# A change to a kernel

A Trainium2 kernel in Tile. Each change is traced through the code before it is run; then its result is given, and at the end why.

## The inputs

From the reference program:

~~~python
D_MODEL = 1024
BATCH = 1
SEQ = 256
DEPTH = 2
GRID_W = 64
CTX_LEN = 256
N_EVEN = (DEPTH + 1) // 2
N_ODD = DEPTH // 2
C_HYENA = D_MODEL // 2
C_NA = D_MODEL - C_HYENA
NA_HEAD_DIM = 32
NA_HEADS = C_NA // NA_HEAD_DIM
NA_WIN_R = 8
NA_WIN_C = 16
NA_QB = 16
NA_BAND = NA_QB + NA_WIN_C
HYENA_ORDER = 2
HYENA_SHORT = 3
HYENA_EMB = 33
HYENA_BANDS = (HYENA_EMB - 1) // 2
HYENA_FILTER_HID = 64
HYENA_FAST_DECAY = 0.3
HYENA_SLOW_DECAY = 1.5
HYENA_TARGET = 1e-2
F_GROUPS = 4
D_FF = 2816
N_EXPERTS = 8
TOP_K = 2
D_FF_EXPERT = 3584
N_MOD = 6
EPS = 1e-6
NEG_INF = -1e30
N_MIXERS = 2
N_RET = (DEPTH + 1) // 2
N_S5 = DEPTH // 2
RET_HEADS = 4
RET_DK = D_MODEL // RET_HEADS
RET_DV = 2 * RET_DK
RET_QK = RET_HEADS * RET_DK
RET_V = RET_HEADS * RET_DV
RET_PROJ = 2 * RET_QK + 2 * RET_V
RET_CHUNK = 128
ROPE_BASE = 10000.0
S5_GROUP = 16
S5_GROUPS = D_MODEL // S5_GROUP
S5_STATE = 64
DT_MIN = 1e-3
DT_MAX = 1e-1
CONV_W = 3
_drawn_inputs = setup_inputs
def setup_inputs(seed=0):
    out = dict(first_inputs(seed))
    for name, value in second_inputs(seed + 1).items():
        if name != "x":
            out[name + "_2"] = value
    return out
def setup_inputs(seed=0):
    import zlib
    import numpy as np
    out = dict(_drawn_inputs(seed))
    spreads = {}
    factors = {'hy_f_b1': 2.96,
     'hy_f_b2': 3.605,
     'na_rpb': 4.767,
     's5_lam_re_2': 64.0,
     's5_log_dt_2': 120.672,
     's5_b_re_2': 192.016,
     's5_b_im_2': 23.382,
     's5_c_re_2': 172.856,
     's5_c_im_2': 25.269,
     'ffn_conv_b_2': 5.171,
     'final_norm_g_2': 22.693,
     'hy_f_freq': 3.258,
     's5_lam_im_2': 5.511,
     'hy_short_b': 2.702,
     'b_router': 2.708}
    for name, (base, spread) in spreads.items():
        noise = np.random.default_rng([zlib.crc32(name.encode()), seed]).standard_normal(out[name].shape)
        drawn = base * np.exp(spread * noise) if base else spread * noise
        out[name] = __import__('jax').numpy.asarray(drawn.astype(out[name].dtype))
    for name, factor in factors.items():
        out[name] = (out[name] * factor).astype(out[name].dtype)
    return out
~~~

## The kernel

This version passes the check below. Parts that the changes do not touch are left out, as marked.

~~~python
import math
from contextlib import ExitStack, contextmanager
import heapq
import numpy as np
import concourse.bass as bass
import concourse.tile as tile
from concourse import mybir
F32 = mybir.dt.float32
F32R = mybir.dt.float32r
I32 = mybir.dt.int32
AF = mybir.ActivationFunctionType
OP = mybir.AluOpType
AX = mybir.AxisListType
# ... lines 14 to 16 left out
L = 256
D = 1024
# ... lines 19 to 21 left out
NE = 8
# ... lines 23 to 30 left out
def constants():
# ... lines 32 to 34 left out
    sel = np.zeros((128, 2), f)
# ... lines 36 to 69 left out
    half = np.arange(128, dtype=f)
# ... lines 71 to 112 left out
        return np.stack([w.reshape(8, 128, n, 128).transpose(2, 1, 0, 3) for w in (w1, w3)], axis=2)
# ... lines 114 to 148 left out
class Buf:
    def __init__(self, sch, pool, shape, dt, name, tag, bufs, psum):
        self.sch, self.pool, self.shape, self.dt = sch, pool, list(shape), dt
        self.name, self.tag, self.bufs, self.psum = name, tag, bufs, psum
        self.real = None
        self.log = []
        self.done = 0.0
    def get(self):
        if self.real is None:
            self.real = self.pool.tile(self.shape, self.dt, name=self.name, tag=self.tag, bufs=self.bufs)
        return self.real
class View:
    def __init__(self, buf, chain, p, ix, dtype):
        self.buf, self.chain, self.p, self.ix, self.dtype = buf, chain, p, ix, dtype
# ... lines 163 to 172 left out
    def __getitem__(self, key):
        key = key if isinstance(key, tuple) else (key,)
        k0 = key[0]
        lo, hi, st = k0.indices(self.p[1] - self.p[0])
        return self._next(lambda v: v[key], (self.p[0] + lo, self.p[0] + hi), self.ix[key[1:]])
    def bitcast(self, dt):
        return self._next(lambda v: v.bitcast(dt), dtype=dt)
    def fold(self, *shape):
        cur = list(self.ix.shape)
        a, b = "abcd"[:len(cur)], "wxyz"[:len(shape)]
        def f(v):
            if len(cur) > 1:
                v = v.rearrange(f"p {' '.join(a)} -> p ({' '.join(a)})")
            if len(shape) > 1:
                v = v.rearrange(f"p ({' '.join(b)}) -> p {' '.join(b)}", **dict(zip(b, shape)))
            return v
        return self._next(f, ix=self.ix.reshape(shape))
    def bcast(self, *shape):
        return self._next(lambda v: v.to_broadcast([int(v.shape[0])] + list(shape)),
                          ix=np.broadcast_to(self.ix, shape))
    def rev(self):
        def f(v):
            p, q = [list(x) for x in v.ap]
            return bass.AP(tensor=v.tensor, offset=v.offset + (q[1] - 1) * q[0], ap=[p, [-q[0], q[1]]])
# ... lines 197 to 202 left out
class Pool:
    def __init__(self, sch, pool, bufs, psum=False):
        self.sch, self.pool, self.bufs, self.psum = sch, pool, bufs, psum
    def tile(self, shape, dt, name, tag=None, bufs=None):
        b = Buf(self.sch, self.pool, shape, dt, name, tag or name, bufs or self.bufs, self.psum)
        n = 1
        for s in shape[1:]:
            n *= s
        v = View(b, (), (0, shape[0]), np.arange(n, dtype=np.int32).reshape(shape[1:]), dt)
        if self.sch.direct:
            b.get()
        return v
# ... lines 215 to 218 left out
class Queue:
    def __init__(self, sch, eng, obj):
        self.sch, self.eng, self.obj = sch, eng, obj
# ... lines 222 to 225 left out
class Sched:
    XLAT = 0.08
    def __init__(self, tc):
        self.tc, nc = tc, tc.nc
        self.direct = False
        self.ops = []
        self.V = Queue(self, "DVE", nc.vector)
        self.A = Queue(self, "ACT", nc.scalar)
        self.G = Queue(self, "POOL", nc.gpsimd)
        self.T = Queue(self, "PE", nc.tensor)
        self.Q = Queue(self, "SP", nc.sync)
        self.table = None
    def pool(self, pool, bufs, psum=False):
        return Pool(self, pool, bufs, psum)
    def cost(self, q, m, args, kw):
# ... lines 241 to 243 left out
        if m == "dma_start":
            big = max((v for v in args if isinstance(v, View)), key=lambda v: v.ix.size, default=None)
# ... lines 246 to 281 left out
        op.fn = lambda: getattr(obj, m)(*[_real(a) for a in args], **{k: _real(v) for k, v in kw.items()})
# ... lines 283 to 286 left out
    def matmuls(self, calls):
        mm = self.tc.nc.tensor.matmul
        def run():
            for o, a, b, st, sp in calls:
                mm(_real(o), _real(a), _real(b), start=st, stop=sp, skip_group_check=True)
        if self.direct:
            run()
            return
        op = Op()
        op.eng, op.func, op.fn = "PE", None, run
        op.cost, op.lat = sum(self.cost(self.T, "matmul", c[:3], {})[0] for c in calls), 0.1
        self.add(op, [c[1] for c in calls] + [c[2] for c in calls], [c[0] for c in calls])
    def add(self, op, ins, outs):
        op.idx = len(self.ops)
        deps = {}
        op.bufs = []
# ... lines 303 to 322 left out
    def flush(self):
# ... lines 324 to 334 left out
        first = {}
# ... lines 336 to 342 left out
        live = {}
        for k, bs in tagq.items():
            free[k] = [0.0] * bs[0].bufs
        held = set()
# ... lines 347 to 350 left out
        pos = {b: i for k, bs in tagq.items() for i, b in enumerate(bs)}
# ... lines 352 to 356 left out
        order = []
# ... lines 358 to 377 left out
        while count < n:
            best = None
            for e in engs:
# ... lines 381 to 385 left out
                for idx, o in sorted(q)[:40]:
                    st, k = slot_time(o)
# ... lines 388 to 397 left out
            if best is None:
                stuck = [(o.idx, o.eng) for e in engs for _, o in avail[e]][:5]
                raise RuntimeError(f"scheduler stuck at {count}/{n}: {stuck} "
# ... lines 401 to 405 left out
            for b in need(o):
# ... lines 407 to 409 left out
                held.add(b)
                wake.append(k)
            c = o.cost
            if o.eng == "ACT" and o.func is not None and o.func != table:
# ... lines 414 to 417 left out
            order.append(o)
            count += 1
            done = o.end + o.lat
            for b in o.bufs:
                rem[b] -= 1
                b.done = max(b.done, done)
                if rem[b] == 0 and b in first:
                    k = (id(b.pool), b.tag)
                    free[k].append(b.done)
                    wake.append(k)
# ... lines 428 to 438 left out
        with self.tc.manual_schedule():
            for o in order:
                o.fn()
        for o in ops:
            for b in o.bufs:
                b.log = []
                b.done = 0.0
        self.ops = []
class Split:
    def __init__(self, hi, lo):
        self.hi, self.lo = hi, lo
# ... lines 450 to 467 stand in the diff
        p = stack.enter_context(self.tc.tile_pool(name=name, bufs=bufs, **kw))
        return self.S.pool(p, bufs, space == PSUM)
    @contextmanager
    def segment(self, name, psum, wh=3, pools=()):
        with ExitStack() as st:
# ... lines 473 to 478 stand in the diff
            yield [self.pool(st, f"{name}_{i}", b) for i, b in enumerate(pools)]
            self.S.flush()
            if n:
                self.rings.pop()
    def ps(self, tag="mm"):
        return self.psum.tile([128, 512], F32, name="ps_" + tag, tag=tag, bufs=self.banks[tag])
    def mg(self, out, pairs, chunk=99, first=True, last=True):
        n = len(pairs)
        calls = [(out, a, b, first and i == 0, last and i == n - 1) for i, (a, b) in enumerate(pairs)]
        for i in range(0, n, chunk):
            self.S.matmuls(calls[i:i + chunk])
    def load(self, pool, name, shape, dt=F32, src=None, tag=None):
        t = pool.tile(shape, dt, name="k_" + name, tag=tag)
        self.Q.dma_start(t, self.I[name] if src is None else src)
        return t
    def weights(self, src):
        order = [p for p, n in self.rings for _ in range(n)]
        p = order[self.turn % len(order)]
        self.turn += 1
        w = p.tile([128, 2048], F32, name="w", tag="w")
        shape = [int(s) for s in src.shape[1:]]
        v = w[:, :full(shape)].fold(*shape)
        self.Q.dma_start(v, src)
        return v
    def split_weights(self, src, parts=2):
        w = self.weights(src)
        shape = [int(s) for s in src.shape[1:]]
        h = self.wh.tile([128, 2048], F32R, name="wh", tag="wh")[:, :full(shape)].fold(*shape)
        lo = self.wh.tile([128, 2048], F32R, name="wl", tag="wl")[:, :full(shape)].fold(*shape)
        step = -(-shape[0] // parts)
        for i in range(0, shape[0], step):
            s = slice(i, min(shape[0], i + step))
            self.A.activation(h[:, s], w[:, s], AF.Copy)
            self.V.tensor_sub(lo[:, s], w[:, s], h[:, s].bitcast(F32))
        return Split(h, lo)
    def start(self):
        c = self.const
        self.ones = c.tile([128, 128], F32, name="ones")
        self.V.memset(self.ones, 1.0)
# ... lines 518 to 523 left out
    def load_x(self):
        I, c = self.I, self.const
        self.ident = self.load(c, "ident", [128, 128])
        self.xT = c.tile([128, 8, L], F32, name="xT")
        self.Q.dma_start(self.xT, I["x"])
        self.normg = self.load(c, "norm_g", [128, 6, 8])
# ... lines 530 to 535 left out
    def ada_first(self, p):
        sel = self.load(p, "sel", [128, 2])
# ... lines 538 to 557 left out
        for _ in range(n):
# ... lines 559 to 582 left out
        ps = self.ps()
# ... lines 584 to 603 left out
    def norm_mod(self, h, layer, part, g):
        self.ada_until(layer, part + 2)
        m = self.mods[layer]
        a = self.scale_cols(m, part + 1, g, "modA")
        return self.modulate(h, self.xT, a, m[:, 8 * part:8 * part + 8])
# ... lines 609 to 615 left out
    def fm(self, ps, w, x, ks, cols, k0=0, first=True, last=True):
        pairs = []
        for k in ks:
            wh, wl = w.hi[:, k - k0, cols], w.lo[:, k - k0, cols]
            pairs += [(wh, x.hi[:, k]), (wh, x.lo[:, k]), (wl, x.hi[:, k])]
        self.mg(ps, pairs, 6, first, last)
    def tm(self, ps, w, x, cols):
# ... lines 623 to 627 left out
    def residual(self, m, ps, layer, part):
        g = self.mods[layer][:, 8 * part + m:8 * part + m + 1]
        self.V.scalar_tensor_tensor(self.xT[:, m], ps, g, self.xT[:, m], op0=OP.mult, op1=OP.add)
# ... lines 631 to 655 left out
        V = self.V
# ... lines 657 to 662 left out
    def filters(self, p, x8, x8b, dp):
        V, A = self.V, self.A
        I = self.I
# ... lines 666 to 668 left out
        w1 = self.load(p, "f_w1", [33, 64])
        w2 = self.load(p, "f_w2", [64, 64])
        fv = self.load(p, "f_v", [64, 4])
        w3 = x8()[0:64]
# ... lines 673 to 682 left out
        cur = feats
        for j, w in enumerate((w1, w2)):
# ... lines 685 to 691 left out
            cur = ft[0:64, 3 + j]
            A.activation(cur, arg, AF.Sin)
        self.K = []
        for o in range(2):
            sd = x8b().fold(2, 2, 512)
            S, Df = sd[:, 0], sd[:, 1]
# ... lines 698 to 732 left out
    def long_conv(self, P, tp, u, o):
        K = self.K[o]
        for i in range(2):
            U = []
            for part in range(2):
                ps = self.ps("hy")
                f0 = (part * 2 + i) * 128
# ... lines 740 to 747 left out
    def mixer(self):
        I, V, A = self.I, self.V, self.A
        with ExitStack() as st:
# ... lines 751 to 753 left out
            with self.segment("win", dict(mm=4, hy=3, tp=1), wh=2, pools=(1, 3)) as (p, pb):
# ... lines 755 to 763 left out
                tok = [p.tile([128, 2, 512], F32, name=f"tok{j}") for j in range(2)]
# ... lines 765 to 782 left out
                            pt = self.ps("tp")
# ... lines 784 to 805 left out
                kk, vv = x8("kk").fold(4, 512), x8("vv").fold(4, 512)
# ... lines 807 to 833 left out
    def attention(self, p, pb, qT, kk, vv, cat):
        V, A, G = self.V, self.A, self.G
        mask = self.load(p, "mask", [128, 2, L])
        qz = []
        for i in range(2):
            t = p.tile([128, 4, L], F32, name=f"qz{i}")
            G.memset(t, 0.0)
            qz.append(t)
        for hc4 in range(4):
            q = qz[hc4 % 2]
            for r in range(4):
                s = slice(32 * r, 32 * r + 32)
                A.activation(q[s, r], qT[s, hc4], AF.Copy)
            bias = []
            for c in range(2):
                bt = pb.tile([128, 4, L], F32, name="bias")
                bias.append(bt)
                o = 2048 * hc4 + 128 * c
                self.Q.dma_start(bt, self.Rd.raw(lambda v, o=o: bass.AP(
                    tensor=v.tensor, offset=v.offset + o, ap=[[1, 128], [512, 4], [1, L]])))
                G.tensor_tensor(bt, bt, mask[:, c:c + 1].bcast(4, L), OP.add)
            pv = self.ps("pv")
            for r in range(4):
                hd = 4 * hc4 + r
                pt = pb.tile([128, 4, L], F32, name="pt")
                for c in range(2):
                    ps = self.ps("sc")
                    self.mg(ps, [(q[:, r, c * 128:c * 128 + 128], kk[:, hc4])])
                    V.tensor_add(ps[:, :L], ps[:, :L], bias[c][:, r])
                    nm = pb.tile([128, 4], F32, name="nm", bufs=4)
                    V.tensor_reduce(nm[:, 0:1], ps, AX.X, OP.max, negate=True)
                    pr = pb.tile([128, 512], F32, name="pr", bufs=4)
                    A.activation(pr, ps, AF.Exp, bias=nm[:, 0:1], accum_out=nm[:, 1:2])
                    V.reciprocal(nm[:, 2:3], nm[:, 1:2])
                    V.tensor_scalar(pr, pr, nm[:, 2:3], None, op0=OP.mult)
                    pt_ps = self.ps("pt")
                    for kc in range(4):
                        self.T.transpose(pt_ps[:, kc * 128:kc * 128 + 128], pr[:, kc * 128:kc * 128 + 128],
                                         self.ident)
                    A.activation(pt[:, :, c * 128:c * 128 + 128], pt_ps.fold(4, 128), AF.Copy)
                self.mg(pv[32 * r:32 * r + 32, :L],
                        [(vv[:, kc, hd * 32:hd * 32 + 32], pt[:, kc]) for kc in range(4)])
            self.put(cat, 4 + hc4, pv[:, :L].rev())
    def ffn(self):
        I = self.I
        with self.segment("ffn", dict(mm=8), wh=3, pools=(1, 3)) as (p, pb):
            h = self.norm_mod(self.hilo(p, 8, "h"), 0, 3, self.normg[:, 1])
            g = self.hilo(p, 22, "g")
            def up(m, a, b):
                s = pb.tile([128, L], F32, name="s")
                self.A.activation(s, a, AF.Silu)
                self.V.tensor_mul(s, s, b)
                self.put(g, m, s)
            self.dense_pair(I["ffn_up"], h, up, fill=self.ada)
            self.ada_until(0, 6)
# ... lines 889 to 895 stand in the diff
            X = p.tile([128, 2, 4, 512], F32, name="fA")
            y = self.hilo(p, 8, "fy")
            for g in range(4):
                for tck in range(2):
                    ps = self.ps()
                    self.mg(ps, [(h[:, 2 * g + k, tck * 128:tck * 128 + 128], cs[:, k]) for k in range(2)])
                    if tck:
                        self.V.tensor_copy(X[:, tck, g], ps)
                    else:
                        self.A.activation(X[:, tck, g], ps, AF.Copy)
            for g in range(4):
                for k in range(2):
                    ps = self.ps()
                    self.mg(ps[:, :L], [(X[:, tck, g, part * 256 + k * 128:part * 256 + k * 128 + 128],
                                         cl[:, tck, part * 256:part * 256 + 256])
                                        for part in range(2) for tck in range(2)])
                    self.put(y, 2 * g + k, ps[:, :L])
            self.ada_until(1, 3)
            self.dense(I["w_four"], y, 8, lambda m, ps: self.residual(m, ps, 1, 2), fill=self.ada)
# ... lines 915 to 1128 stand in the diff
            self.V.scalar_tensor_tensor(self.xT[:, k], self.xT[:, k], self.normg[:, 4, k:k + 1], r,
                                        op0=OP.mult, op1=OP.mult)
    def retention(self):
        I, V, A, G = self.I, self.V, self.A, self.G
        with self.segment("ret", dict(mm=4, st=1, o=2, tp=1), wh=2, pools=(1, 2)) as (p, po):
            self.final1()
            sn = p.tile([128, L], F32, name="sn")
            cn = p.tile([128, L], F32, name="cn")
            posi = p.tile([128, L], I32, name="posi")
            self.Q.dma_start(posi, I["pos"].to_broadcast([128, L]))
            invf = self.load(p, "invf", [128, 1])
            ang = p.tile([128, L], F32, name="ang")
            V.tensor_copy(ang, posi)
            V.tensor_scalar(ang, ang, invf, None, op0=OP.mult)
# ... lines 1143 to 1146 left out
            A.activation(cn, tmp, AF.Sin, scale=-1.0, bias=self.halfpi)
            dret = self.load(p, "dret", [128, 2, 4, L])
            qk = [p.tile([128, 8, L], F32, name=f"rqk{j}") for j in range(2)]
            v = p.tile([128, 2, 4, 512], F32, name="rv")
            sg = p.tile([128, 16, L], F32, name="rsg")
            h2 = p.tile([128, 16, L], F32R, name="h", tag="x")
            h = self.norm_mod(Split(h2[:, 0:8], h2[:, 8:16]), 2, 0, None)
            for j in range(2):
                for t in range(4):
                    w = self.split_weights(I["ret_in"][4 * j + t])
                    raw = po.tile([128, 2, L], F32, name="rraw")
                    for m in range(2):
                        ps = self.ps()
                        self.fm(ps[:, :L], w, h, range(8), slice(128 * m, 128 * m + 128))
                        A.activation(raw[:, m], ps[:, :L], AF.Copy, scale=1.0 if j == 0 else 1.0 / 16)
                    d = qk[j][:, 2 * t:2 * t + 2]
                    t1 = po.tile([128, 2, L], F32, name="rt1")
                    V.tensor_mul(d, raw, cn.fold(1, L).bcast(2, L))
                    G.tensor_mul(t1, raw, sn.fold(1, L).bcast(2, L))
                    V.tensor_sub(d[:, 0], d[:, 0], t1[:, 1])
                    V.tensor_add(d[:, 1], d[:, 1], t1[:, 0])
            for t in range(8):
                w = self.split_weights(I["ret_in"][8 + t])
                ps = self.ps()
                for c in range(2):
                    self.tm(ps[:, c * L:c * L + L], w, h, slice(c * 128, c * 128 + 128))
                A.activation(v[:, :, t // 2, (t % 2) * L:(t % 2) * L + L], ps.fold(2, L), AF.Copy)
            q, k = qk
            st = {}
# ... lines 1176 to 1183 left out
            for hd in range(4):
                st = po.tile([128, 2, L], F32, name="rst")
                for mc in range(2):
                    n0 = 128 * mc
                    ps = self.ps("st")
# ... lines 1189 to 1191 left out
                for t in range(2):
# ... lines 1193 to 1203 left out
                    pt = self.ps("tp")
# ... lines 1205 to 1207 left out
                    gg = sg[d]
# ... lines 1209 to 1213 left out
    def conv_ffn(self, l, fill=None):
        layer = 2 + l
        V, A = self.V, self.A
        with self.segment("conv", dict(mm=8), wh=3, pools=(1, 3)) as (p, pb):
# ... lines 1218 to 1221 left out
            def up(m, val, gate):
# ... lines 1223 to 1233 left out
    def s5_params(self, p):
        I, V, A = self.I, self.V, self.A
        T = lambda n: p.tile([128, 32], F32, name=n)
        slots = self.load(p, "slots", [128, L])
# ... lines 1238 to 1252 left out
        A.activation(sh, th, AF.Sin, scale=0.5)
# ... lines 1254 to 1272 left out
        V.tensor_scalar(phh, phh, 1536.0, None, op0=OP.add)
# ... lines 1274 to 1278 left out
        def fill(n=1):
            for s in range(self.s5_at, min(32, self.s5_at + n)):
                X = self.small.tile([128, L], F32, name="fzA", tag="z")
# ... lines 1282 to 1289 left out
    def s5(self):
        I, V, A, G = self.I, self.V, self.A, self.G
        mag, fz = self.s5mag, self.s5f
        fr, fi = self.s5fri
        with self.segment("s5", dict(mm=4, bu=2, y=2), wh=2, pools=(1, 2)) as (p, pw):
# ... lines 1295 to 1307 left out
            for hf in range(2):
                s_ = slice(64 * hf, 64 * hf + 64)
# ... lines 1310 to 1318 left out
            for c in range(8):
# ... lines 1320 to 1322 left out
                for s4 in range(4):
# ... lines 1324 to 1329 left out
                    for r in range(2):
                        self.mg(ps[:, r * L:r * L + L], [(bw[:, r, s4], u[:, c])])
                    pv = ps.fold(2, L)
                    sb, cb_ = sc[:, 0:1].bcast(2, L), sc[:, 1:2].bcast(2, L)
                    a1 = pw.tile([128, 2, L], F32, name="a15")
                    b1 = pw.tile([128, 2, L], F32, name="b15")
                    V.tensor_mul(a1, pv, cb_)
                    V.tensor_mul(b1, pv, sb)
                    w = pw.tile([128, 2, L], F32, name="w5")
                    G.tensor_add(w[:, 0], a1[:, 0], b1[:, 1])
                    G.tensor_sub(w[:, 1], a1[:, 1], b1[:, 0])
                    mg = mag[:, s:s + 1].bcast(L)
                    for r in range(2):
                        V.tensor_tensor_scan(w[:, r], mg, w[:, r], 0.0, OP.mult, OP.add)
                    a2 = pw.tile([128, 2, L], F32, name="a25")
                    b2 = pw.tile([128, 2, L], F32, name="b25")
                    V.tensor_mul(a2, w, cb_)
                    G.tensor_mul(b2, w, sb)
                    self.mg(py[32 * s4:32 * s4 + 32, :L],
                            [(CC[:, ci, s], rhs) for ci, rhs in ((0, a2[:, 0]), (1, b2[:, 1]), (2, b2[:, 0]),
                                                                (2, a2[:, 1]))])
                yy = pw.tile([128, L], F32, name="y5")
                V.scalar_tensor_tensor(yy, u[:, c], dsk[:, c:c + 1], py[:, :L], op0=OP.mult, op1=OP.add)
                A.activation(yy, yy, AF.Gelu_apprx_tanh)
                self.put(gy, c, yy)
            def glu(m, a, b):
                s = pw.tile([128, L], F32, name="glus", tag="y5")
                A.activation(s, b, AF.Sigmoid)
                V.tensor_mul(s, s, a)
                self.residual(m, s, 3, 2)
            self.ada_until(3, 3)
            self.dense_pair(I["s5_glu"], gy, glu)
    def block2(self):
        with ExitStack() as st:
            p = self.pool(st, "s5k", 1)
# ... lines 1365 to 1367 left out
                fill(1)
            if self.upto > 6:
                self.conv_ffn(0, both)
            fill(32)
            if self.upto > 7:
                self.s5()
    def finish(self):
        with self.segment("fin", dict(mm=2), wh=0) as _:
            if self.upto >= 10:
                r = self.rstd(self.xT)
                for k in range(8):
                    self.V.scalar_tensor_tensor(self.xT[:, k], self.xT[:, k], self.normg[:, 5, k:k + 1], r,
# ... lines 1380 to 1388 stand in the diff
            if self.upto > 8:
                self.conv_ffn(1)
            self.finish()
def kernel(**inputs):
    import concourse.bacc as bacc
    from concourse.bass_utils import run_bass_kernel_spmd
    nc = bacc.Bacc("TRN2", target_bir_lowering=False, num_devices=1)
    arrays, aps = {}, {}
    for n, v in list(layouts(inputs).items()) + list(constants().items()):
        arrays["in_" + n] = v
        aps[n] = nc.dram_tensor("in_" + n, v.shape, mybir.dt.from_np(v.dtype), kind="ExternalInput").ap()
    out = nc.dram_tensor("out_0", (128, 8, L), F32, kind="ExternalOutput").ap()
# ... lines 1401 to 1404 left out
    return np.ascontiguousarray(y.transpose(2, 1, 0).reshape(1, L, D))
~~~

## The check

Each version is built for the chip and then run in the instruction-level simulator with its race detector on. The run must end, and the outputs must be finite and agree with the reference within bounds. A version can fail by a data race, a semaphore race, a deadlock, NaN or inf, wrong values, a read of memory that it has not written, or a refusal by the build. The simulator fills memory that was never written with NaN and refuses most reads of bytes that still belong to an earlier tile. Tile gives a tile its slot at its first write; tiles of one tag take their slots in the order in which the code first writes them, while other ready work may be reordered; a deadlock over slots is found when the kernel is built.

## Change 1, to the kernel above

~~~diff
--- before.py
+++ after.py
@@ -450,18 +450,18 @@
 def full(shape):
     return int(np.prod(shape))
 class Net:
-    def __init__(self, tc, I, out, upto=99, group=2, extra=None):
+    def __init__(self, tc, I, out, upto=99, extra=None):
         self.tc, self.nc, self.I, self.out = tc, tc.nc, I, out
-        self.upto, self.group = upto, group
-        self.extra = dict(ffn=3, four=4, moe=6, ret=0, conv=0)
+        self.upto = upto
+        self.extra = dict(ffn=3, four=0, spec=7, ret=0, conv=0)
         self.extra.update(extra or {})
         self.S = Sched(tc)
         self.V, self.A, self.G, self.T, self.Q = self.S.V, self.S.A, self.S.G, self.S.T, self.S.Q
         self.stack = ExitStack()
         self.const = self.pool(self.stack, "const", 1)
-        self.small = self.pool(self.stack, "small", 2)
         self.rings = [(self.pool(self.stack, "ring", 4), 4)]
         self.turn = 0
+        self.lag, self.early = 3, 1
         self.ada_at = 8
     def pool(self, stack, name, bufs, space=None):
         kw = {} if space is None else {"space": space}
@@ -473,6 +473,7 @@
             n = self.extra.get(name, 0)
             if n:
                 self.rings.append((self.pool(st, "ring_" + name, n), n))
+            self.small = self.pool(st, "small_" + name, 2)
             self.wh = self.pool(st, "wh_" + name, wh) if wh else None
             self.psum = self.pool(st, "psum_" + name, 1, PSUM)
             self.banks = psum
@@ -889,7 +890,7 @@
             self.dense(I["ffn_dn"], g, 22, lambda m, ps: self.residual(m, ps, 0, 5), fill=self.ada)
     def fourier(self):
         I = self.I
-        with self.segment("four", dict(mm=8), wh=3, pools=(1,)) as (p,):
+        with self.segment("four", dict(mm=8), wh=2, pools=(1,)) as (p,):
             cs = self.load(p, "cs", [128, 2, 512])
             cl = self.load(p, "cl", [128, 2, 512])
             h = self.norm_mod(p.tile([128, 8, L], F32, name="h"), 1, 0, self.normg[:, 2])
@@ -915,214 +916,256 @@
     def moe(self):
         nc, I, tc, V, A = self.nc, self.I, self.tc, self.V, self.A
         engs = (ET.PE, ET.Activation, ET.DVE)
+        order = []
+        for t in range(28 + self.lag):
+            if t < 28:
+                order.append((2 * (t // 7), t % 7))
+            if t >= self.lag:
+                order.append((2 * ((t - self.lag) // 7) + 1, (t - self.lag) % 7))
+        first = {e: order.index((e, 0)) for e in range(NE)}
+        last = {e: order.index((e, 6)) for e in range(NE)}
+        def fetch(e, s):
+            up = [[self.weights(I[n][e, s, j]) for j in range(2)] for n in ("moe_w1", "moe_w3")]
+            return up, [self.weights(I["moe_w2"][e, s, j]) for j in range(2)]
         with ExitStack() as st:
             p = self.pool(st, "mo", 1)
+            pl = self.pool(st, "lane", 3)
             slots = self.load(p, "slots", [128, L])
-            tok = p.tile([128, 2, 2, D], F32R, name="tok")
-            sel = p.tile([128, 2, NE], F32, name="selm")
-            pos = p.tile([128, 2, NE], F32, name="posm")
-            gate = p.tile([128, 2, NE], F32, name="gatem")
+            self.mo = mo = dict(slots=slots, tok=p.tile([128, 2, 2, D], F32R, name="tok"),
+                                sel=p.tile([128, 2, NE], F32, name="selm"), pos=p.tile([128, 2, NE], F32, name="posm"),
+                                gate=p.tile([128, 2, NE], F32, name="gatem"))
             cnt = p.tile([1, NE], I32, name="cnt")
+            ex = {}
             with self.segment("mor", dict(mm=6, tp=2), wh=0, pools=(1,)) as (pr,):
-                tri = self.load(pr, "tri", [128, 128])
-                wr = self.load(pr, "w_rout", [128, 8, NE])
-                br = pr.tile([128, NE], F32, name="br")
-                self.Q.dma_start(br, I["b_rout"].to_broadcast([128, NE]))
-                h = self.norm_mod(pr.tile([128, 8, L], F32, name="h"), 1, 3, self.normg[:, 3])
-                lg = pr.tile([128, 2, NE], F32, name="lg")
-                for t in range(2):
-                    ps = self.ps()
-                    self.mg(ps[:, :NE], [(h[:, k, t * 128:t * 128 + 128], wr[:, k]) for k in range(8)], 1)
-                    V.tensor_add(lg[:, t], ps[:, :NE], br)
-                for t in range(2):
-                    for q in range(2):
-                        ps = self.ps("tp")
-                        for c in range(4):
-                            self.T.transpose(ps[:, c * 128:c * 128 + 128],
-                                             h[:, 4 * q + c, t * 128:t * 128 + 128], self.ident)
-                        s = slice(q * 512, q * 512 + 512)
-                        A.activation(tok[:, 0, t, s], ps, AF.Copy)
-                        V.tensor_sub(tok[:, 1, t, s], ps, tok[:, 0, t, s].bitcast(F32))
-                desc = pr.tile([128, 2, NE], F32, name="desc")
-                V.tensor_scalar(desc, slots[:, 0:2 * NE].fold(2, NE), -1.0, float(NE), op0=OP.mult, op1=OP.add)
-                V.tensor_scalar(desc[:, 1], desc[:, 1], float(NE), None, op0=OP.add)
-                mx = pr.tile([128, 2, 2], F32, name="mx")
-                eq = pr.tile([128, 2, NE], F32, name="eq")
-                tm = pr.tile([128, 2, 1], F32, name="tm")
-                oh = []
-                for j in range(2):
-                    V.tensor_reduce(mx[:, :, j], lg, AX.X, OP.max)
-                    V.tensor_tensor(eq, lg, mx[:, :, j:j + 1].bcast(2, NE), OP.is_equal)
-                    V.tensor_mul(eq, eq, desc)
-                    V.tensor_reduce(tm[:, :, 0], eq, AX.X, OP.max)
-                    o = pr.tile([128, 2, NE], F32, name=f"oh{j}")
-                    V.tensor_tensor(o, desc, tm.bcast(2, NE), OP.is_equal)
-                    oh.append(o)
-                    if j == 0:
-                        big = pr.tile([128, 2, NE], F32, name="big")
-                        V.tensor_scalar(big, o, -3.0e38, None, op0=OP.mult)
-                        V.tensor_add(lg, lg, big)
-                V.tensor_add(sel, oh[0], oh[1])
-                for t in range(2):
-                    ps = self.ps()
-                    self.mg(ps[:, :NE], [(tri, sel[:, t])] + ([(self.ones, sel[:, 0])] if t else []))
-                    V.tensor_copy(pos[:, t], ps[:, :NE])
-                ps = self.ps()
-                self.mg(ps[:, :NE], [(self.ones, sel[:, t]) for t in range(2)])
-                V.tensor_copy(cnt, ps[0:1, :NE])
-                pw = pr.tile([128, 2, 3], F32, name="pw")
-                V.tensor_sub(pw[:, :, 0], mx[:, :, 1], mx[:, :, 0])
-                A.activation(pw[:, :, 0], pw[:, :, 0], AF.Exp)
-                V.tensor_scalar(pw[:, :, 1], pw[:, :, 0], 1.0, None, op0=OP.add)
-                V.reciprocal(pw[:, :, 1], pw[:, :, 1])
-                V.tensor_mul(pw[:, :, 2], pw[:, :, 0], pw[:, :, 1])
-                V.tensor_tensor(gate, oh[0], pw[:, :, 1:2].bcast(2, NE), OP.mult)
-                V.tensor_tensor(eq, oh[1], pw[:, :, 2:3].bcast(2, NE), OP.mult)
-                V.tensor_add(gate, gate, eq)
+                self.route(pr, cnt)
+                early = {}
+                for e in range(2):
+                    ex[e] = self.expert(pl, e)
+                    for f in range(0, 8, 2):
+                        self.gather(ex[e], f)
+                for n in range(self.early):
+                    early[n] = fetch(*order[n])
             self.S.direct = True
             regs = [nc.values_load(cnt.real()[0:1, e:e + 1], engines=engs, min_val=0, max_val=256)
                     for e in range(NE)]
-            with self.segment("moe", dict(mm=8), wh=0, pools=(1, 2)) as (px, pw_):
-                ot2 = {}
-                for T in (2, 4):
-                    t_ = px.tile([128, T, L], F32R, name=f"ot2{T}")
-                    self.G.memset(t_.bitcast(F32), 0.0)
-                    ot2[T] = t_
-                for g0 in range(0, NE, self.group):
-                    self.moe_group(px, pw_, range(g0, g0 + self.group), slots, tok, sel, pos, gate, regs, ot2)
+            with self.segment("moe", dict(mm=4, acc=4), wh=0, pools=(1, 2)) as (px, pw):
+                self.px, self.pw = px, pw
+                todo = {}
+                def at(n, f):
+                    todo.setdefault(n, []).append(f)
+                for e in range(NE):
+                    if e > 1:
+                        n = first[e] - 5
+                        def begin(e=e):
+                            ex[e] = self.expert(pl, e)
+                        at(n, begin)
+                        for f in range(0, 8, 2):
+                            at(n + 1 + f // 2, lambda e=e, f=f: self.gather(ex[e], f))
+                    at(last[e], lambda e=e: self.scatter0(ex[e], regs[e]))
+                    at(last[e] + 1, lambda e=e: self.scatter1(ex[e], regs[e]))
+                    at(last[e] + 2, lambda e=e: self.scatter2(ex[e], regs[e]))
+                prev = None
+                for n, st_ in enumerate(order + [None, None]):
+                    cur = None
+                    if st_ is not None:
+                        e, s = st_
+                        up, dn = early.get(n) or fetch(e, s)
+                        gg = [pw.tile([128, 512], F32, name=f"gg{b}", bufs=1) for b in range(4)]
+                        cur = dict(e=e, s=s, up=up, dn=dn, gg=gg, x=ex[e])
+                    self.step(cur, prev, regs)
+                    prev = cur
+                    for f in todo.get(n, ()):
+                        f()
             self.S.direct = False
-    def moe_group(self, px, pw, es, slots, tok, sel, pos, gate, regs, ot2):
-        I, tc, V, A, T_ = self.I, self.tc, self.V, self.A, self.T
-        G = len(es)
-        xg = px.tile([128, G, 8, L], F32, name="xg")
-        oh = px.tile([128, G, 2, L], F32R, name="ohm")
-        gs = px.tile([128, G, 2, 4], F32, name="gslot")
-        y = px.tile([128, G, 4, 512], F32, name="ymoe")
-        for i, e in enumerate(es):
-            for t in range(2):
-                V.tensor_scalar(oh[:, i, t], slots, pos[:, t, e:e + 1], sel[:, t, e:e + 1],
-                                op0=OP.is_equal, op1=OP.mult)
-            for f in range(8):
-                ps = self.ps()
-                self.mg(ps[:, :L], [(tok[:, hl, t, f * 128:f * 128 + 128], oh[:, i, t])
-                                    for t in range(2) for hl in range(2)])
-                if f % 2:
-                    V.tensor_copy(xg[:, i, f], ps[:, :L])
-                else:
-                    A.activation(xg[:, i, f], ps[:, :L], AF.Copy)
+    def route(self, pr, cnt):
+        I, V, A, mo = self.I, self.V, self.A, self.mo
+        tri = self.load(pr, "tri", [128, 128])
+        wr = self.load(pr, "w_rout", [128, 8, NE])
+        br = pr.tile([128, NE], F32, name="br")
+        self.Q.dma_start(br, I["b_rout"].to_broadcast([128, NE]))
+        h = self.norm_mod(pr.tile([128, 8, L], F32, name="h"), 1, 3, self.normg[:, 3])
+        lg = pr.tile([128, 2, NE], F32, name="lg")
+        for t in range(2):
             ps = self.ps()
-            for b in range(4):
-                for v, T in ((0, 2), (1, 4)):
-                    M = 128 // T
-                    for q in range(T):
-                        self.mg(ps[M * q:M * q + M, 4 * v + b:4 * v + b + 1],
-                                [(oh[:, i, t, 64 * b:64 * b + M].bitcast(F32), gate[:, t, e:e + 1])
-                                 for t in range(2)])
-            V.tensor_copy(gs[:, i], ps[:, 0:8].fold(2, 4))
-        def hid(i, b, T, gg, w1, w3, mid=None):
-            M, nw = 128 // T, 512 // T
+            self.mg(ps[:, :NE], [(h[:, k, t * 128:t * 128 + 128], wr[:, k]) for k in range(8)], 1)
+            V.tensor_add(lg[:, t], ps[:, :NE], br)
+        for t in range(2):
+            for q in range(2):
+                ps = self.ps("tp")
+                for c in range(4):
+                    self.T.transpose(ps[:, c * 128:c * 128 + 128],
+                                     h[:, 4 * q + c, t * 128:t * 128 + 128], self.ident)
+                s = slice(q * 512, q * 512 + 512)
+                A.activation(mo["tok"][:, 0, t, s], ps, AF.Copy)
+                V.tensor_sub(mo["tok"][:, 1, t, s], ps, mo["tok"][:, 0, t, s].bitcast(F32))
+        desc = pr.tile([128, 2, NE], F32, name="desc")
+        V.tensor_scalar(desc, mo["slots"][:, 0:2 * NE].fold(2, NE), -1.0, float(NE), op0=OP.mult, op1=OP.add)
+        V.tensor_scalar(desc[:, 1], desc[:, 1], float(NE), None, op0=OP.add)
+        mx = pr.tile([128, 2, 2], F32, name="mx")
+        eq = pr.tile([128, 2, NE], F32, name="eq")
+        tm = pr.tile([128, 2, 1], F32, name="tm")
+        oh = []
+        for j in range(2):
+            V.tensor_reduce(mx[:, :, j], lg, AX.X, OP.max)
+            V.tensor_tensor(eq, lg, mx[:, :, j:j + 1].bcast(2, NE), OP.is_equal)
+            V.tensor_mul(eq, eq, desc)
+            V.tensor_reduce(tm[:, :, 0], eq, AX.X, OP.max)
+            o = pr.tile([128, 2, NE], F32, name=f"oh{j}")
+            V.tensor_tensor(o, desc, tm.bcast(2, NE), OP.is_equal)
+            oh.append(o)
+            if j == 0:
+                big = pr.tile([128, 2, NE], F32, name="big")
+                V.tensor_scalar(big, o, -3.0e38, None, op0=OP.mult)
+                V.tensor_add(lg, lg, big)
+        V.tensor_add(mo["sel"], oh[0], oh[1])
+        for t in range(2):
             ps = self.ps()
-            for m, w in ((0, w1), (1, w3)):
-                for k in range(8):
-                    for t in range(T):
-                        self.S.matmuls([(ps[M * t:M * t + M, m * nw:m * nw + nw], xg[:, i, k, b * 64:b * 64 + M],
-                                         w[k // 4][:, k % 4, t * nw:t * nw + nw], k == 0, k == 7)])
-                if m == 0 and mid is not None:
-                    mid()
-            sg = pw.tile([128, 256], F32, name="sg")
-            A.activation(sg[:, :nw], ps[:, 0:nw], AF.Silu)
-            V.tensor_mul(gg[:, :nw], sg[:, :nw], ps[:, nw:2 * nw])
-            if T == 4 and b == 0:
-                V.memset(gg[:, nw:], 0.0)
-        def tr(gg, gt, nj):
+            self.mg(ps[:, :NE], [(tri, mo["sel"][:, t])] + ([(self.ones, mo["sel"][:, 0])] if t else []))
+            V.tensor_copy(mo["pos"][:, t], ps[:, :NE])
+        ps = self.ps()
+        self.mg(ps[:, :NE], [(self.ones, mo["sel"][:, t]) for t in range(2)])
+        V.tensor_copy(cnt, ps[0:1, :NE])
+        pw = pr.tile([128, 2, 3], F32, name="pw")
+        V.tensor_sub(pw[:, :, 0], mx[:, :, 1], mx[:, :, 0])
+        A.activation(pw[:, :, 0], pw[:, :, 0], AF.Exp)
+        V.tensor_scalar(pw[:, :, 1], pw[:, :, 0], 1.0, None, op0=OP.add)
+        V.reciprocal(pw[:, :, 1], pw[:, :, 1])
+        V.tensor_mul(pw[:, :, 2], pw[:, :, 0], pw[:, :, 1])
+        V.tensor_tensor(mo["gate"], oh[0], pw[:, :, 1:2].bcast(2, NE), OP.mult)
+        V.tensor_tensor(eq, oh[1], pw[:, :, 2:3].bcast(2, NE), OP.mult)
+        V.tensor_add(mo["gate"], mo["gate"], eq)
+    def expert(self, pl, e):
+        mo, V = self.mo, self.V
+        x = dict(e=e, oh=pl.tile([128, 2, L], F32R, name="ohm"), xg=pl.tile([128, 8, L], F32, name="xg"),
+                 y=pl.tile([128, 4, 512], F32, name="ymoe"))
+        for t in range(2):
+            V.tensor_scalar(x["oh"][:, t], mo["slots"], mo["pos"][:, t, e:e + 1], mo["sel"][:, t, e:e + 1],
+                            op0=OP.is_equal, op1=OP.mult)
+        return x
+    def gather(self, x, f0):
+        ps = self.ps()
+        for f in range(2):
+            c = (f0 + f) * 128
+            self.mg(ps[:, f * L:f * L + L], [(self.mo["tok"][:, hl, t, c:c + 128], x["oh"][:, t])
+                                            for t in range(2) for hl in range(2)])
+        self.V.tensor_copy(x["xg"][:, f0], ps[:, :L])
+        self.A.activation(x["xg"][:, f0 + 1], ps[:, L:], AF.Copy)
+    def blocks(self, reg, b, fn, ahead=None):
+        tc = self.tc
+        def tail():
+            with tc.If(reg > 64 * b + 32) as cmp:
+                fn(b, 2)
+            with cmp.Else():
+                fn(b, 4)
+        if b == 3:
+            tail()
+            return
+        with tc.If(reg > 64 * b + 64) as cmp:
+            if ahead is not None:
+                ahead(b + 1)
+            fn(b, 2)
+            self.blocks(reg, b + 1, fn, ahead)
+        with cmp.Else():
+            tail()
+    def step(self, cur, prev, regs):
+        V, A, T_, pw = self.V, self.A, self.T, self.pw
+        gt = pw.tile([128, 4, L], F32, name="gt", bufs=1)
+        def tr(b):
             ps = self.ps()
-            for j in range(nj):
-                T_.transpose(ps[:, j * 128:j * 128 + 128], gg[:, j * 128:j * 128 + 128], self.ident)
-            V.tensor_copy(gt[:, :nj * 128], ps[:, :nj * 128])
-        def down(i, b, s, T, gt, w2):
-            M, nj, nd = 128 // T, 4 // T, 1024 // T
+            for j in range(4):
+                T_.transpose(ps[:, j * 64:j * 64 + 64], prev["gg"][b][64:128, j * 128:j * 128 + 128],
+                             self.ident[64:128, 64:128])
+            V.tensor_copy(gt[:, b], ps[:, :L])
+        def hid(b, T):
+            M, nw = 128 // T, 1024 // T
+            ps = self.ps()
+            for k in range(8):
+                for t in range(T):
+                    w = cur["up"][t // (T // 2)][k // 4]
+                    c = t % (T // 2) * nw
+                    self.S.matmuls([(ps[M * t:M * t + M, :nw], cur["x"]["xg"][:, k, b * 64:b * 64 + M],
+                                     w[:, k % 4, c:c + nw], k == 0, k == 7)])
+                if k == 3 and b == 0 and prev is not None:
+                    tr(0)
+            sg = pw.tile([128, 512], F32, name="sg")
+            A.activation(sg[64:128, :nw], ps[0:64, :nw], AF.Silu)
+            V.tensor_mul(cur["gg"][b][64:128, :nw], sg[64:128, :nw], ps[64:128, :nw])
+            if T == 4:
+                V.memset(cur["gg"][b][64:128, nw:], 0.0)
+        def down(b, T):
+            M, nd = 128 // T, 1024 // T
             ps = self.ps()
             for kk in range(4):
-                o = (kk % nj) * 128 + (kk // nj) * M
+                o = 64 * kk if T == 2 else 64 * (kk % 2) + 32 * (kk // 2)
                 for t in range(T):
-                    self.S.matmuls([(ps[M * t:M * t + M, :nd], gt[:, o:o + M],
-                                     w2[kk // 2][:, kk % 2, t * nd:t * nd + nd], kk == 0, kk == 3)])
-            if s == 0:
-                V.tensor_copy(y[:, i, b, :nd], ps[:, :nd])
+                    self.S.matmuls([(ps[M * t:M * t + M, :nd], gt[:, b, o:o + M],
+                                     prev["dn"][kk // 2][:, kk % 2, t * nd:t * nd + nd], kk == 0, kk == 3)])
+            y = prev["x"]["y"][:, b, :nd]
+            if prev["s"] == 0 and T == 4:
+                V.memset(prev["x"]["y"][:, b, nd:], 0.0)
+            if prev["s"] == 0:
+                V.tensor_copy(y, ps[:, :nd])
             else:
-                V.tensor_add(y[:, i, b, :nd], y[:, i, b, :nd], ps[:, :nd])
-        def tree(reg, b, fn):
-            if b > 3:
-                return
-            def half(b):
-                with tc.If(reg > 64 * b + 32) as cmp:
-                    fn(b, 2)
-                    tree(reg, b + 1, fn)
-                with cmp.Else():
-                    fn(b, 4)
-            if b == 0:
-                half(b)
-            else:
-                with tc.If(reg > 64 * b):
-                    half(b)
-        prev = None
-        steps = [(s, i, e) for s in range(7) for i, e in enumerate(es)]
-        for st in steps + [None]:
-            cur = None
-            if st is not None:
-                s, i, e = st
-                w1 = [self.weights(I["moe_w1"][e, s, j]) for j in range(2)]
-                w3 = [self.weights(I["moe_w3"][e, s, j]) for j in range(2)]
-                w2 = [self.weights(I["moe_w2"][e, s, j]) for j in range(2)]
-                cur = dict(gg=[pw.tile([128, 256], F32, name=f"gg{b}") for b in range(4)],
-                           gt=pw.tile([128, 256], F32, name="gt0"), w2=w2, s=s, i=i, e=e)
-                def mid():
-                    if prev is not None:
-                        tr(prev["gg"][0], prev["gt"], 2)
-                with tc.If(regs[e] > 32) as cmp:
-                    hid(i, 0, 2, cur["gg"][0], w1, w3, mid)
-                with cmp.Else():
-                    hid(i, 0, 4, cur["gg"][0], w1, w3, mid)
-            elif prev is not None:
-                tr(prev["gg"][0], prev["gt"], 2)
-            if prev is not None:
-                def tail(b, T, v=prev):
-                    gt = v["gt"]
-                    if b:
-                        gt = pw.tile([128, 256], F32, name="gtb")
-                        tr(v["gg"][b], gt, 4 // T)
-                    down(v["i"], b, v["s"], T, gt, v["w2"])
-                tree(regs[prev["e"]], 0, tail)
-            if cur is not None:
-                tree(regs[e], 1, lambda b, T: hid(i, b, T, cur["gg"][b], w1, w3))
-            prev = cur
-        for i, e in enumerate(es):
-            def scat(b, T, i=i, e=e):
-                M, nd, v = 128 // T, 1024 // T, T // 2 - 1
-                yf = pw.tile([128, 512], F32, name="yf", bufs=1)
-                ys = pw.tile([128, 2, 512], F32R, name="ys", bufs=1)
-                A.activation(yf[:, :nd], y[:, i, b, :nd], AF.Copy, scale=gs[:, i, v, b:b + 1])
-                A.activation(ys[:, 0, :nd], yf[:, :nd], AF.Copy)
-                V.tensor_sub(ys[:, 1, :nd], yf[:, :nd], ys[:, 0, :nd].bitcast(F32))
-                o2 = ot2[T]
-                dup = pw.tile([128, 2, 128], F32, name="dup", bufs=1)
-                for t in range(2):
-                    V.tensor_copy(dup[:, t].fold(T, M), oh[:, i, t, 64 * b:64 * b + M].bitcast(F32).fold(1, M)
-                                  .bcast(T, M))
-                ps = self.ps()
-                for t in range(2):
-                    T_.transpose(ps[:, t * 128:t * 128 + 128], dup[:, t], self.ident)
-                for q in range(T):
-                    s_ = slice(M * q, M * q + M)
-                    V.tensor_copy(o2[s_, q], ps[s_, 0:256])
-                for f in range(nd // 128):
-                    for h2 in range(0, T, 2):
-                        ps = self.ps()
-                        self.mg(ps, [(ys[:, hl, f * 128:f * 128 + 128], o2[:, h2:h2 + 2].fold(512))
-                                     for hl in range(2)])
-                        for q in range(2):
-                            self.residual(f + nd // 128 * (h2 + q), ps[:, q * 256:q * 256 + 256], 1, 5)
-            tree(regs[e], 0, scat)
+                V.tensor_add(y, y, ps[:, :nd])
+        if cur is not None:
+            reg = regs[cur["e"]]
+            with self.tc.If(reg > 32) as cmp:
+                hid(0, 2)
+            with cmp.Else():
+                hid(0, 4)
+        elif prev is not None:
+            tr(0)
+        if prev is not None:
+            self.blocks(regs[prev["e"]], 0, down, tr)
+        if cur is not None:
+            with self.tc.If(reg > 64):
+                self.blocks(reg, 1, hid)
+    def scatter0(self, x, reg):
+        x["dup"] = dup = self.px.tile([128, 4, 2, 128], F32, name="dup")
+        def fn(b, T):
+            M = 128 // T
+            for t in range(2):
+                self.V.tensor_copy(dup[:, b, t].fold(T, M), x["oh"][:, t, 64 * b:64 * b + M].bitcast(F32).fold(1, M)
+                                   .bcast(T, M))
+        self.blocks(reg, 0, fn)
+    def gated(self, x, b):
+        ys = x["ys"][:, b % 2]
+        y, g = x["y"][:, b], x["gs"][:, b:b + 1]
+        self.A.activation(ys[:, 0], y, AF.Copy, scale=g)
+        self.V.scalar_tensor_tensor(ys[:, 1], y, g, ys[:, 0].bitcast(F32), op0=OP.mult, op1=OP.subtract)
+    def scatter1(self, x, reg):
+        tc, dup, e = self.tc, x["dup"], x["e"]
+        x["ot"] = ot = self.px.tile([128, 4, L], F32R, name="ot")
+        x["gs"] = gs = self.px.tile([128, 4], F32, name="gs")
+        x["ys"] = self.px.tile([128, 2, 2, 512], F32R, name="ys")
+        def fn(b):
+            ps = self.ps()
+            for t in range(2):
+                self.T.transpose(ps[:, t * 128:t * 128 + 128], dup[:, b, t], self.ident)
+            self.mg(ps[:, L:L + 1], [(dup[:, b, t], self.mo["gate"][:, t, e:e + 1]) for t in range(2)])
+            self.V.tensor_copy(ot[:, b], ps[:, :L])
+            self.V.tensor_copy(gs[:, b:b + 1], ps[:, L:L + 1])
+        def nest(b):
+            with tc.If(reg > 64 * b):
+                fn(b)
+                if b < 3:
+                    nest(b + 1)
+        fn(0)
+        nest(1)
+        self.gated(x, 0)
+    def scatter2(self, x, reg):
+        acc = [self.ps("acc") for _ in range(4)]
+        def fn(b, T):
+            M = 128 // T
+            for f in range(8):
+                h, c = divmod(f, 8 // T)
+                s = slice(M * h, M * h + M)
+                self.mg(acc[f // 2][:, f % 2 * L:f % 2 * L + L],
+                        [(x["ys"][s, b % 2, hl, c * 128:c * 128 + 128], x["ot"][s, b]) for hl in range(2)],
+                        first=b == 0, last=True)
+        self.blocks(reg, 0, fn, lambda b: self.gated(x, b))
+        for f in range(8):
+            self.residual(f, acc[f // 2][:, f % 2 * L:f % 2 * L + L], 1, 5)
     def final1(self):
         r = self.rstd(self.xT)
         for k in range(8):
@@ -1380,9 +1423,17 @@
                                                 op0=OP.mult, op1=OP.mult)
             for k in range(0, 8, 4):
                 self.Q.dma_start(self.out[:, k:k + 4], self.xT[:, k:k + 4])
+    def spectral(self):
+        n = self.extra["spec"]
+        with ExitStack() as st:
+            self.rings.append((self.pool(st, "ring_moe", n), n))
+            self.fourier()
+            if self.upto > 3:
+                self.moe()
+            self.rings.pop()
     def run(self):
         with self.stack:
-            steps = [self.mixer, self.ffn, self.fourier, self.moe, lambda: None, self.retention, self.block2]
+            steps = [self.mixer, self.ffn, self.spectral, lambda: None, lambda: None, self.retention, self.block2]
             for i, s in enumerate(steps):
                 if self.upto > i:
                     s()
~~~

### Trace

**1. Hunks in order.**
- `__init__`: drops `group` and the kernel-wide `small` pool; the extra rings become `four=0`, `spec=7`; adds `lag=3`, `early=1`.
- `segment`: opens a `small_<name>` pool per segment.
- `fourier`: `wh` goes from 3 to 2.
- - `moe`: new `order`; pool `lane` (bufs 3: `ohm`, `xg`, `ymoe`); `expert` and `gather` for experts 0 and 1 and the first step's `fetch` move into segment "mor"; PSUM becomes `mm=4, acc=4`.
- `route`: the old routing code, moved.
- `gather`: two groups in one bank, evacuated by V and A.
- `blocks`: new If tree.
- `step`: `gt` and `gg` with bufs 1; w1 and w3 split over partition halves.
- `scatter0/1/2`, `gated`: tags `dup`, `ot`, `gs`, `ys`, `acc`.
- `spectral`: a ring of 7 slots around `fourier` and `moe`.

**2. Order and todo.** t=0..2 give n=0,1,2 = (0,0),(0,1),(0,2). For 3≤t≤27 the even lane sits at n=2t−3 and the odd lane at 2t−2. t=28..30 give n=53..55.
- first/last: e0 0/9, e1 4/16, e2 11/23, e3 18/30, e7 46/55.
- `scatter2(7)` is at n=57, and `order + [None, None]` ends at 57.
- `scatter1(0)` runs after step 10, whose `down` has prev=(0,6), so `y` is complete.
- Lane slots: e2 begins at n=6 (third slot). e3 begins at 13, after e0's last read at 10–11. e4 begins at 25−5=20, after e1's end at 18. Three slots suffice.
- The gathers for e2 run at n=7..10, ahead of its first use at 11.

**3. Weight ring.** There are 11 slots and 6 tiles per step. Step n holds its 6 tiles plus prev's 2 `dn`, which makes 8. A tile reuses the slot of the tile 11 earlier. Step n's first `up` tile therefore takes the slot of step n−2's second `up` tile, and its last `up` tile takes a `dn` slot of step n−2, read in step n−1. Step n's `dn` tiles take step n−1's first `up` slots. No tile waits on a reader inside its own step.

**4. `gg` with bufs 1.** Can cur's write to `gg0` come before prev's read? `tr(0)` is emitted at k==3 inside `hid(0)`, and the write `V.tensor_mul(cur["gg"][b]...)` follows it in both branches. For b≥1, `tr(b)` runs in `blocks(prev, 0, down, tr)`, ahead of `blocks(reg, 1, hid)`. Reads precede the slot's reuse. Whether Tile accepts a release whose last reader lies in both branches of the same If as the new write depends on the builder.

**5. Coverage of `gg`, `gt`, `y`.** `hid(b≥1)` runs when reg>64b, and `ahead(b+1)` runs under `reg > 64*b+64`, the same condition.
- T=4 writes 256 columns and `memset(... nw:)` fills the rest, so `tr` reads 512 written columns.
- T=4 layout: tiles t=0,1 are w1 at partitions 0–63, with hidden halves 0:256 and 256:512. After `tr`, column block j (0,1) holds [32 tokens of half 0 | 32 tokens of half 1]. For kk=2, `o=64*(kk%2)+32*(kk//2)` gives 32, which is hidden 256:384. This matches `dn[1][:,0]`.
- `y[:, b, nd:]` is zeroed at s=0 for T=4, so `gated` reads written bytes.
- The activation reads `ps[0:64]` and writes `sg[64:128]`. The multiply has one SBUF input and one PSUM input, both starting at partition 64, which is legal.

**6. `gather`.** Group f=0 (columns 0:256) finishes all four matmuls before f=1's start flag clears the bank's bits. The data stays and nothing more accumulates into group 0. V and A read one tile's bank, and Tile serializes two engines on a bank. `scatter1` follows the same pattern: the transposes finish, then `mg(ps[:, L:L+1])` starts.

**7. `scatter2` written-bits.** f=0 writes `acc[0][:, 0:256]` and f=1 writes `acc[0][:, 256:512]`. Both are in one bank and cover all 128 partitions (M=128 columns of `ys`). At b=0 both use `first=True`. The Trainium skill, "PSUM — Partial Sum Buffer", states that a first matmul clears the written-bits of the whole bank on the quadrants it writes, and that a matmul without the flag overwrites where the bit is clear.
- b=0, f=0: clear the bank, write hi, add lo. Bits 0:256 are set.
- b=0, f=1: clear the bank again. Bits 0:256 are now clear, and 256:512 get set.
- b=1, f=0, `first=False`: the bits are clear, so it overwrites and block 0's sum for chunk 0 is lost. f=1 adds correctly.

The same holds for f=2,4,6. Block 1 runs only when `reg > 64`. With 256 tokens × 2 picks over 8 experts the counts sum to 512, with mean 64. Unless all eight counts equal 64 exactly, one exceeds 64, and `b_router` is scaled by 2.708. That expert's first 64 tokens lose its output in half of the features. The values stay finite, and `skip_group_check=True` is passed on these matmuls.

**8. `scatter2` row tiles.** `s = slice(M*h, ...)` is the contraction partition range, with `h = f // (8//T)`.
- T=2: f=0..3 use h=0 and f=4..7 use h=1.
- T=4: f=2h and 2h+1 share h.

Within a block each bank sees one row tile. Across blocks, `acc[1]` is written from rows 0–63 (T=2) and then from rows 32–63 (T=4), and `acc[2]` from 64–127 and then 64–95. These row groups overlap, and they lie in different If bodies, which are scheduled as discrete units. The skill page on PSUM warns of collisions between different row tiles of one tiling mode, and that case does not arise here. In `step`, `tr` uses rows 64–127, writing its own `ps` tile.

**9. `ys` halves.** `gated(b+1)` writes `ys[:, (b+1)%2]` before `fn(b)` reads `b%2`. `gated(2)` rewrites half 0 after `fn(0)` in program order, on one tile whose accesses Tile tracks. `gs[:, b]` and `ot[:, b]` are written under `reg > 64*b`, which equals the read condition.

**10. `small` per segment.** `fill` allocates from `self.small`. In `both` it is called inside the conv segment, so that pool is open. `fill(32)` outside a segment loops from `self.s5_at`. Whether work remains there, and whether `s5_params` uses `small`, lies in lines that are left out.

**11. Space per partition, in "moe".**
- Rings: 11×8 = 88 KiB.
- `lane`: 3×(2+8+8) = 54.
- `mo`: about 9.5.
- `px`: 4+4+8 = 16.
- `pw`: `gg` 8, `gt` 4, `sg` 4 = 16.
- Subtotal 183.5, plus `xT` 8, `ident` and `ones` 1, gives about 193 before the unseen constants, against about 208.

In "four": rings 88, `wh` 2×2×8 = 32, `cs`/`cl` 8, `h` 8, `X` 16, `y` 16, which is 168 plus the `small` pool and the constants. In "mor": 88+54+9.5+about 10 = 161.5 plus the constants. PSUM uses 4+4 = 8 banks, and "mor" 6+2 = 8.

**12. Weighing.** A refusal by the build remains possible through the closed `small` pool or the bufs-1 release inside an If, but neither follows from the printed lines. No unordered access and no unwritten read was found. The overwrite in step 7 occurs on every schedule once any expert has more than 64 tokens, and the simulator follows the written-bits. The forecast is a run that ends with finite outputs that differ from the reference beyond the bounds.

Verdict before the run: it gives wrong values (chance of passing: 8 in 100).

### Result

The version deadlocked.

~~~text
DeadlockException: Deadlock detected!
Tile gg0_6014 (needed by I-6045, InstTensorTensor from kernel.py::271) is waiting for a slot of tag 'gg0' (without tag= or offset=, a tile's tag is its name) of pool 'moe_1' (bufs=1); all of that tag's slots are held by gg0_5722.
If the tiles on a line above must be live at the same time, raise bufs= for their tag or give some of them another tag.
  line 1452, in kernel: with tile.TileContext(nc) as tc:
~~~

## Trying a fix

The message says that `gg0_6014`, written by InstTensorTensor I-6045, waits for the one slot of `gg0` in `moe_1`, held by `gg0_5722`. In `step`, `hid(0, 2)` stands in an If and `hid(0, 4)` in its Else; each calls `tr(0)`, which reads prev's `gg0`, then writes cur's by `V.tensor_mul`. Step 4 took each branch alone. Over the whole code the old tile, written before this If and read in it, keeps its slot until the If ends, so its release comes after the write that needs its slot. `bufs=1` set this off. `gg0` needs two slots, which keeps `tr(0)` between the matmuls. `gg1` to `gg3` and `gt` finish their old reads before any new first write. Step 7's start flag in `scatter2` is a separate fault, also mended: only the even `f` may clear a bank.

~~~diff
--- before.py
+++ after.py
@@ -971,5 +971,5 @@
                         e, s = st_
                         up, dn = early.get(n) or fetch(e, s)
-                        gg = [pw.tile([128, 512], F32, name=f"gg{b}", bufs=1) for b in range(4)]
+                        gg = [pw.tile([128, 512], F32, name=f"gg{b}", bufs=1 if b else 2) for b in range(4)]
                         cur = dict(e=e, s=s, up=up, dn=dn, gg=gg, x=ex[e])
                     self.step(cur, prev, regs)
@@ -1163,5 +1163,5 @@
                 self.mg(acc[f // 2][:, f % 2 * L:f % 2 * L + L],
                         [(x["ys"][s, b % 2, hl, c * 128:c * 128 + 128], x["ot"][s, b]) for hl in range(2)],
-                        first=b == 0, last=True)
+                        first=b == 0 and f % 2 == 0, last=True)
         self.blocks(reg, 0, fn, lambda b: self.gated(x, b))
         for f in range(8):
~~~

Two slots hold prev's and cur's `gg0`; the step after reuses one whose readers, in both branches, are already past. The cost is 2 KiB, taking step 11's sum to about 195 KiB before unseen constants, against about 208. In `scatter2` the even `f` clears the bank's bits on all four quadrants, the odd `f` then overwrites its own columns, and later blocks add to both, given queue order on TensorE. Unprinted constants and a later hidden fault remain the risk; a pass is likely. Chance of passing: 77 in 100.

The patched version was refused by the build.

~~~text
ValueError: Not enough space for pool "moe_1" with 18 kb per partition, max_allocated=0 in MemoryType.SB. There was 17.78125 kb per partition left
  Pool allocated at kernel.py:468
  line 1453, in kernel: Net(tc, aps, out).run()
  line 1435, in run: with self.stack:
~~~

### A second try, on top of the first

The first try fell short: its second `gg0` slot outgrew the space left, and the refusal came while the kernel was traced, before slots are assigned, so neither the deadlock's cure nor the `scatter2` flag has yet been tested. Pool `moe_1` is `pw`. A tile of 512 fp32 columns is 2 KiB per partition: `gg0` 2×2, `gg1` to `gg3` 3×2, `gt` 4, and `sg` 2×2 by the pool's two buffers, which is the message's 18 kb; 17.78125 kb is left. The patch must give back at least 0.21875 kb. `sg` can: each `hid` call writes its own `sg` by the activation and reads it last in `V.tensor_mul` of the same branch, so one slot suffices. The pool then needs 16 kb, as in the failing version.

~~~diff
--- before.py
+++ after.py
@@ -1088,5 +1088,5 @@
                 if k == 3 and b == 0 and prev is not None:
                     tr(0)
-            sg = pw.tile([128, 512], F32, name="sg")
+            sg = pw.tile([128, 512], F32, name="sg", bufs=1)
             A.activation(sg[64:128, :nw], ps[0:64, :nw], AF.Silu)
             V.tensor_mul(cur["gg"][b][64:128, :nw], sg[64:128, :nw], ps[64:128, :nw])
~~~

At 16 kb the pool fits, and `moe_1` is the last pool that the segment opens. One slot of `sg` cannot repeat the `gg0` deadlock, because no later branch reads an earlier branch's tile: every write of `sg` follows the previous tile's only read in code order. `gg0` keeps two slots. What remains is an untested run of the written-bits cure in `scatter2` and of the If trees; a pass is likely. Chance of passing: 82 in 100.

The patched version passed the check.

The run confirms that the three hunks together pass; the patched version was not run on a chip, and no run tested the `scatter2` flag alone. The patch cures the deadlock. It gives up the second `sg` slot, so one block's Silu cannot overlap the multiply of the block before. By the same rule, moving `tr(0)` ahead of the If should also do, since the read then stands outside the If and before it; no run tried it. "about 195 KiB" should be about 202: `tok` alone takes 16 KiB.

## Why change 1 failed

The deciding rule is that a slot is freed only after every reader of its tile in the code, in whichever arm of an If/Else it stands, and that a tile written before an If and read in it keeps its slot until the If ends. It comes from the message and the code, and the run with a second slot bears it out. Before the change the same read (`mid`) stood in both arms, but `pools=(1, 2)` gave every `gg{b}` two slots.

On a chip. The build stops while the instructions are being ordered, so no program exists and nothing reaches a chip.

The trace in hindsight. Step 4 reached the place. It wrote "Reads precede the slot's reuse" from the order inside each arm and left the release open. Step 12 said it does not follow "from the printed lines" and classed it as a refusal, though a wait over slots counts as a deadlock found at build, so its forecast of a run that ends was false. The diff showed the drop from two slots to `bufs=1`, with `tr(0)` in both arms.

Step 7's fault is sound by the Trainium skill, "PSUM — Partial Sum Buffer", but the build stopped before it could show, and no run had it alone. The patched version removes it with `first=b == 0 and f % 2 == 0`.

Step 11: `tok` is 2×2×1024×4 bytes = 16 KiB, so `mo` is about 17 KiB, not 9.5. The "moe" total is about 200, not 193, before the unseen constants, and the "mor" sum is about 169, not 161.5, before the `small` pool and any constants. The margin was thin: with 17.78125 kb left for `moe_1`, its 16 kb fit and 18 did not.

Step 3: the first `dn` tile takes step n−2's second `dn` slot. Only the second takes step n−1's first `up` slot.

To carry over. When a change cuts a tag to `bufs=1` in code with If/Else, check whether an old tile written before the If is read inside it, in whichever arm, while the new tile is first written inside it too; if so, a second slot, whose space has to be counted, or moving that read ahead of the If can cure it. Rank such a build-time wait ahead of any fault in values.
